# A change to a kernel

A Trainium2 kernel in raw Bass. Each change is traced through the code before it is run; then its result is given, and at the end why.

## The inputs

From the reference program:

~~~python
D_MODEL = 1024
BATCH = 1
SEQ = 256
DEPTH = 2
DEC_BATCH = 8
DEC_SEQ = 8
PAST_LEN = 1024
PAGE_SIZE = 128
N_A = DEPTH // 2
N_B = DEPTH - N_A
GLA_HEADS = 4
GLA_DK = D_MODEL // 2
GLA_DV = D_MODEL
GLA_DKH = GLA_DK // GLA_HEADS
GLA_DVH = GLA_DV // GLA_HEADS
GLA_GATE_RANK = 16
GLA_GATE_TAU = 16.0
GLA_CHUNK = 64
GLA_IN = 2 * GLA_DK + 2 * GLA_DV + GLA_GATE_RANK
FOX_HEADS = 8
FOX_HD = D_MODEL // FOX_HEADS
FOX_DIM = FOX_HEADS * FOX_HD
FOX_BLOCK_Q = 128
FOX_BF_MIN = 2.0
FOX_BF_MAX = 12.0
KV_OUT = 2 * FOX_DIM + FOX_HEADS
N_EXPERTS = 64
TOP_K = 8
N_GROUPS = 8
TOPK_GROUPS = 4
D_EXPERT = 256
D_SHARED = 256
ROUTED_SCALE = 2.5
EXPERT_BLOCK = 128
DEEPNORM_ALPHA = (2 * DEPTH) ** 0.25
DEEPNORM_BETA = (8 * DEPTH) ** -0.25
LN_EPS = 1e-5
RMS_EPS = 1e-6
kernel_name = 'yoco_gla_fox_moe_decoder_step'
~~~

The reference program's inputs, by name, type and shape:

~~~text
x_prompt: float32 [1, 256, 1024]
x_sample: float32 [8, 8, 1024]
c_prompt: float32 [1, 1024]
c_sample: float32 [8, 1024]
state_gla: float32 [1, 8, 4, 128, 256]
cache_k: float32 [80, 128, 8, 128]
cache_v: float32 [80, 128, 8, 128]
cache_logf: float32 [80, 128, 8]
page_table: int32 [8, 8]
gla_w_in: float32 [1, 1024, 3088]
gla_w_a2: float32 [1, 16, 512]
gla_b_a: float32 [1, 512]
gla_norm_g: float32 [1, 256]
gla_w_o: float32 [1, 1024, 1024]
kv_w_mod: float32 [1024, 2048]
kv_b_mod: float32 [2048]
kv_w: float32 [1024, 2056]
fox_b_f: float32 [8]
fox_w_q: float32 [1, 1024, 1024]
fox_w_o: float32 [1, 1024, 1024]
ada_w: float32 [2, 1024, 6144]
ada_b: float32 [2, 6144]
ln_g: float32 [2, 2, 1024]
ln_b: float32 [2, 2, 1024]
router_w: float32 [2, 1024, 64]
router_bias: float32 [2, 64]
exp_w_gate: float32 [2, 64, 1024, 256]
exp_w_up: float32 [2, 64, 1024, 256]
exp_w_down: float32 [2, 64, 256, 1024]
sh_w_gate: float32 [2, 1024, 256]
sh_w_up: float32 [2, 1024, 256]
sh_w_down: float32 [2, 256, 1024]
~~~

## The kernel

This version passes the check below. Parts that the changes do not touch are left out, as marked.

~~~python
from contextlib import ExitStack
import concourse.bass as bass
import numpy as np
from concourse import mybir
F32 = mybir.dt.float32
I32 = mybir.dt.int32
ALU = mybir.AluOpType
ACT = mybir.ActivationFunctionType
AX = mybir.AxisListType.X
ds = bass.ds
P = 128
D = 1024
KT = D // P
SEQ, DB, DT = 256, 8, 8
# ... lines 15 to 19 left out
ST = 2
# ... lines 21 to 27 left out
NE, TOPK, NG, TOPG, FE = 64, 8, 8, 4, 256
# ... lines 29 to 37 left out
NOBODY = 1 << 13
NEG = -1e30
# ... lines 40 to 50 stand in the diff
             ("gate_m", 0): 10, ("shift_a", 1): 12, ("scale_a", 1): 14, ("gate_a", 1): 16, ("shift_m", 1): 18,
             ("scale_m", 1): 20, ("gate_m", 1): 22, ("shift_kv", 1): 24, ("scale_kv", 1): 26}
class BankRing:
    def __init__(self, sem, name, banks, jobs, fixed={}):
        self.banks, self.at, self.so_far = banks, {}, {}
        counts, turns = [0] * len(banks), 0
        for job in jobs:
            k = fixed[job] if job in fixed else turns % len(banks)
            turns += job not in fixed
            assert job not in self.at
            self.at[job] = (counts[k], k)
            counts[k] += 1
            self.so_far[job] = tuple(counts)
        self.full = [sem(f"{name}_full{n}") for n in range(len(banks))]
        self.free = [sem(f"{name}_free{n}") for n in range(len(banks))]
    def bank(self, job):
        return self.banks[self.at[job][1]]
    def wait_free(self, eng, job):
        n, k = self.at[job]
        if n:
            eng.wait_ge(self.free[k], n)
    def wait_full(self, eng, job):
        n, k = self.at[job]
        eng.wait_ge(self.full[k], n + 1)
    def is_full(self, job):
        return self.full[self.at[job][1]]
    def is_free(self, job):
        return self.free[self.at[job][1]]
    def wait_freed(self, eng, job):
        n, k = self.at[job]
        eng.wait_ge(self.free[k], n + 1)
    def wait_drained(self, eng, job):
        for k, n in enumerate(self.so_far[job]):
            if n:
                eng.wait_ge(self.free[k], n)
class Steps:
    def __init__(self, eng, sem):
        self.eng, self.sem, self.base, self.n = eng, sem, 0, 0
# ... lines 89 to 91 left out
    def settle(self):
        self.eng.wait_ge(self.sem, self.base + self.n)
# ... lines 94 to 96 left out
class WeightRing:
    def __init__(self):
        self.pos, self.loads, self.owner, self.items = 0, [0] * UNITS, [None] * UNITS, {}
    def take(self, key, units, freed_by, loads=1):
        if self.pos + units > UNITS:
            self.pos = 0
        u = self.pos
        self.pos = (u + units) % UNITS
        waits = {}
        for k in range(u, u + units):
            for s, n in self.owner[k] or ():
                waits[s.name] = (s, max(n, waits.get(s.name, (s, 0))[1]))
            self.owner[k] = freed_by if isinstance(freed_by, list) else [freed_by]
        self.loads[u] += loads
        self.items[key] = (u, self.loads[u], list(waits.values()))
    def at(self, unit):
        self.pos = unit
# ... lines 114 to 150 left out
def hybrid_trunk_step(nc, W, O):
    ctx = ExitStack()
    sems = {}
    def sem(name):
        if name not in sems:
            sems[name] = ctx.enter_context(nc.semaphore(name))
        return sems[name]
# ... lines 158 to 161 left out
    def dram(ap, offset, dims):
        return bass.AP(tensor=ap.tensor, offset=offset, ap=dims)
    with ctx:
        mod_d = scratch("mod_d", [ADA_N // 2 * 32, D])[:, :]
# ... lines 166 to 182 left out
        before = sb("before", [P, P])
# ... lines 184 to 196 left out
        cT = sb("cT", [P, KT, 32])
        ada_bias = sb("ada_bias", [P, 4, P])
        ada_out = sb("ada_out", [P, 4, P])
# ... lines 200 to 214 left out
        psum = [ctx.enter_context(nc.psum_tensor(f"bank{i}", [P, 512], F32)) for i in range(8)]
# ... lines 216 to 330 left out
        def ring_pair(unit):
            return ring[:, unit:unit + 2, :].rearrange("p a (c n) -> p (a c) n", n=512)
        def key_page(j):
            return ring[:, 4 + j // 2, j % 2 * D:(j % 2 + 1) * D]
        def value_page(j):
            return ring[:, j // 2, j % 2 * D:(j % 2 + 1) * D]
        def state_of(t):
            return (upto64, after64, group64, 2) if t < ST else (upto8, after8, group8, 8)
        def sample_ada(b):
# ... lines 340 to 346 stand in the diff
        for b in range(DB):
# ... lines 348 to 351 left out
            fox_dve += ["og_done"] * (b >= 1) + ["p_max_ready", "p_norm_ready", "pt_dve"] + ["sc_half"] * (2 * (b + 1 < DB))
            fox_dve += ["p_max_ready", "p_norm_ready"] + ["max_ready"] * (2 * (b + 1 < DB)) + ["kn_ready"] * (b + 2 < DB)
            fox_dve += ["og_ready"] * 2
        fox_pe += ["ogT_full"]
        fox_dve += ["og_done"]
        events = {
# ... lines 358 to 363 left out
            "dve_event": ["ada_added"] * (FIRST_ADA + ADA_AFTER[0])
            + ["z_neg_ready", "la_ready"]
            + sum([["ada_added"] * ADA_AFTER[j] + ["z_neg_ready", "la_ready"] * (j < 3) for j in (1, 2, 3)], [])
            + (["qd_ready", "kd_ready", "ke_ready", "kdT_ready", "ada_added", "att_ready", "ada_added"]
# ... lines 368 to 374 stand in the diff
            for n, e_name in enumerate(order):
# ... lines 376 to 378 left out
        def wait(eng, event, n):
            eng.wait_ge(sem(owner_of[event]), counts[event][n - 1])
# ... lines 381 to 391 left out
        plan_jobs += [("fox_wo", j, t) for t in range(3) for j in range(2)]
        plan_jobs += [("comb", 1, t) for t in range(3)]
        lin = BankRing(sem, "lin", [0, 1, 5], plan_jobs,
                       {**{("w_in", j, t): 2 for j in range(GLA_FIRST, W_IN_N // 512) for t in range(3)},
                        **{("fox_wo", j, t): (2 * t + j) % 3 for j in range(2) for t in range(3)}})
        stages = ["gla", "gla_o", "moe0", "kv", "fox", "moe1"]
        turn_jobs = [("lf",)]
        for s in stages:
            turn_jobs += [(s, t, half) for t in range(3) for half in range(2)]
# ... lines 401 to 408 stand in the diff
        wr = WeightRing()
        h_full, y_full = sem("h_full"), sem("y_full")
        s_full, v_used, fo_full = sem("s_full"), sem("v_used"), sem("fo_full")
        def plan():
            ada = 0
            for _ in range(FIRST_ADA):
                wr.take(("ada", ada), 2, last_use(adas, ada))
                ada += 1
            for j in range(GLA_FIRST):
                wr.take(("w_in", j), 2, last_use(lin, ("w_in", j, 2)))
                for _ in range(ADA_AFTER[j]):
                    wr.take(("ada", ada), 2, last_use(adas, ada))
                    ada += 1
# ... lines 422 to 428 stand in the diff
            for j in range(2):
                wr.take(("gla_wo", j), 2, last_use(lin, ("gla_wo", j, 2)))
# ... lines 431 to 439 stand in the diff
                wr.take(("pairs", n), 2, [(sem("pairs_used"), n + 1), by_pe], loads=0)
            for j in (2, 3):
                wr.take(("kv", j), 2, last_use(lin, ("kv", j, 2)))
            for j in range(2):
                wr.take(("kv", j), 2, last_use(lin, ("k", 4 * j + 3)))
            for j in range(2):
                wr.take(("w_q", j), 2, last_use(lin, ("w_q", 4 * j + 3)))
            wr.at(0)
            for half in range(2):
                wr.take(("fox_v", half), 2, (fo_full, GROUPS), loads=0)
            for half in range(2):
                wr.take(("fox_k", half), 2, (s_full, PAGES * (DB - 1) + 4 * half + 4), loads=0)
            wr.take(("fox_sc",), 1, (fo_full, GROUPS), loads=0)
            wr.at(4)
            for j in range(2):
                wr.take(("fox_wo", j), 2, last_use(lin, ("fox_wo", j, 2)))
# ... lines 456 to 458 left out
        def weights_landed(eng, key):
            unit, fills, _ = wr.items[key]
# ... lines 461 to 467 stand in the diff
        def over_blocks(eng, body):
            def listed_at(j):
                return eng.value_load(ov_idx[0:1, j if isinstance(j, slice) else ds(j, 1)], min_val=0, max_val=1023)
            def rest():
                with eng.Fori(0, OVER_GROUPS) as group:
                    head = listed_at(group * 8 + OVER_PEELED)
                    with eng.If(head < 512):
                        with eng.Fori(0, 8) as k:
                            j = group * 8 + k + OVER_PEELED
                            col = listed_at(j)
                            with eng.If(col < 512):
# ... lines 479 to 499 left out
        def lin_pieces(job, t):
            bank = psum[lin.bank(job)]
# ... lines 502 to 513 left out
        def _(sp):
            def free_units(key):
                for s, n in wr.items[key][2]:
                    sp.wait_ge(s, n)
# ... lines 518 to 526 stand in the diff
                off = b.offset + j * 512
                sp.dma_start(ada_bias[:, n % 4, :],
                             dram(b, off, [[P, 4], [0, 32], [1, P]])).then_inc(sem(f"ada_bias{n % 4}"), 16)
            def load_linear(key, ap, j):
                unit = free_units(key)
                sp.dma_start(ring[:, unit:unit + 2, :].rearrange("p a n -> p (a n)"), ap[j]).then_inc(unit_full[unit], 16)
            def load_shared(l):
# ... lines 534 to 537 left out
                sp.wait_ge(sem("u_ready"), 3 * (stages.index(stage) + 1))
# ... lines 539 to 541 left out
                sp.dma_start(sh_down[:, :, :], W["sh_w_down"][l].rearrange("(f p) n -> p f n", f=2))\
                  .then_inc(sem("shared_loaded"), 16)
            def load_expert(l, e, s):
                sp.dma_start(ring[:, 3 * s:3 * s + 2, :].rearrange("p a n -> p (a n)"),
                             W["exp_w"][l, ds(e, 1)].rearrange("o p n -> p (o n)")[:, 0:2 * UNIT])\
                  .then_inc(unit_full[3 * s], 16)
            def load_down(l, e, s):
                sp.dma_start(ring[:, 3 * s + 2, :],
                             W["exp_w"][l, ds(e, 1)].rearrange("o p n -> p (o n)")[:, 2 * UNIT:3 * UNIT])\
# ... lines 551 to 556 stand in the diff
                    load_down(l, e, e)
                base = l * NE
# ... lines 559 to 563 left out
                    load_down(l, e, s)
                with sp.Fori(1, NE // 3) as i:
# ... lines 566 to 571 stand in the diff
                sp.dma_start(key_page(j), W["cache_k"][ds(page, 1)].rearrange("o p n -> (o p) n"))\
                  .then_inc(sem(f"k_landed{j}"), 16)
            def load_values(j, page):
                sp.dma_start(value_page(j), W["cache_v"][ds(page, 1)].rearrange("o p n -> (o p) n"))\
# ... lines 576 to 586 left out
            for n in range(FIRST_ADA):
                load_ada(n)
            n = FIRST_ADA
            for j in range(GLA_FIRST):
                load_linear(("w_in", j), W["gla_w_in"], j)
                for _ in range(ADA_AFTER[j]):
                    load_ada(n)
# ... lines 594 to 603 stand in the diff
            for j in range(2):
                load_linear(("w_q", j), W["fox_w_q"], j)
# ... lines 606 to 613 left out
            load_linear(("fox_wo", 0), W["fox_w_o"], 0)
# ... lines 615 to 620 left out
        def _(pool):
# ... lines 622 to 685 left out
            run.do(pool.tensor_copy(ov_code[:, :], ov_code[:, :].bitcast(I32)))
            run.settle()
# ... lines 688 to 701 stand in the diff
                run.run(pool.memset(xg[:, :, :], 0.0))
            def gather(s, landed):
# ... lines 704 to 714 left out
            def experts(l):
                base = l * NE
                wait(pool, "index_ready", l + 1)
# ... lines 718 to 725 left out
                        pool.wait_ge(sem("yi_ready"), e + base)
                        scatter((s + 2) % 3, sem(f"y_stored{(s + 2) % 3}"))
# ... lines 728 to 733 stand in the diff
                    for s in range(3):
# ... lines 735 to 773 left out
                pool.nop().then_inc(sem("pairs_stored"), 1)
# ... lines 775 to 780 stand in the diff
            run.do(pool.memset(qz[:, :, :, :], 0.0))
# ... lines 782 to 784 left out
            pool.wait_ge(sem("u_ready"), 3 * (stages.index("fox") + 1))
# ... lines 786 to 823 left out
        def u_ready(eng, stage, t):
            eng.wait_ge(sem("u_ready"), 3 * SI[stage] + t + 1)
        @block.scalar
        def _(act):
# ... lines 828 to 830 left out
            act.dma_start(ln[0:1, 0, :], W["c_prompt"]).then_inc(sem("c_loaded"), 16)
            act.dma_start(ln[1:9, 0, :], W["c_sample"]).then_inc(sem("c_loaded"), 16)
            act.dma_start(page_col[:, :], W["page_table"].rearrange("b (n o) -> (b n) o", o=1))\
               .then_inc(sem("page_col_loaded"), 16)
            def load_mod(n, dst, name, l, landed):
                c = MOD_CHUNK[(name, l)]
                mod_wait(act, c)
                mod_wait(act, c + 1)
                at = c // 2 * 32 * D
                act.dma_start(dst[:, 0, :], dram(mod_d, at, [[0, P], [1, D]])).then_inc(landed, 16)
# ... lines 841 to 849 left out
            def load_norm(l, sub):
                for i, w in enumerate((W["ln_g"], W["ln_b"])):
                    act.dma_start(ln[:, i, :], row(w[l, sub], D)).then_inc(sem("gate_loaded"), 16)
            def turned_tile(stage, t):
                t0, r = TILES[t]
                for half in range(2):
                    job = (stage, t, half)
                    turn.wait_full(act, job)
                    act.copy(uT[:, 4 * half:4 * half + 4, t0:t0 + r],
                             psum[turn.bank(job)][:, :].rearrange("p (c n) -> p c n", c=4)[:, :, 0:r])\
                       .then_inc(turn.is_free(job), 1)
# ... lines 861 to 876 left out
            for t in range(2):
                act.dma_start(x[:, t, :], W["x_prompt"][0, t * P:(t + 1) * P, :]).then_inc(sem("x_loaded"), 16)
            act.dma_start(x[0:64, 2, :], W["x_sample"].rearrange("b t d -> (b t) d")).then_inc(sem("x_loaded"), 16)
            act.dma_start(w_small[:, :, 0:RANK], W["gla_w_in_rest"][0].rearrange("p (c n) -> p c n", c=KT)).then_inc(small, 16)
            act.dma_start(w_a2[:, :], W["gla_w_a2"][0]).then_inc(small, 16)
            turn.wait_full(act, ("lf",))
            act.copy(lf_pages[:, 0, :].rearrange("p (j h b) -> p h b j", j=PAGES, h=FH),
                     psum[turn.bank(("lf",))][:, :].rearrange("p (h b j) -> p h b j", h=FH, b=DB))\
               .then_inc(turn.is_free(("lf",)), 1)
            act.dma_start(b_a[:, :], row(W["gla_b_a"], GD)).then_inc(small, 16)
            act.dma_start(norm_g[:, :], row(W["gla_norm_g"], GV)).then_inc(small, 16)
            act.dma_start(b_f[:, :], row(W["fox_b_f"], FH)).then_inc(small, 16)
            act.dma_start(pages[:, :], W["page_table"].rearrange("(o b) n -> o (b n)", o=1)).then_inc(small, 16)
            for n in range(2):
                lin.wait_full(act, ("suf", n))
                act.copy(mgate[0:64, 1, n * 512:(n + 1) * 512], psum[lin.bank(("suf", n))][0:64, :])\
                   .then_inc(lin.is_free(("suf", n)), 1)
            lin.wait_drained(act, ("suf", 1))
            act.dma_start(bias_d, mgate[0:64, 1, :]).then_inc(sem("bias_stored"), 16)
            def w_in_out(j, t):
# ... lines 897 to 900 left out
                ins.then_inc(lin.is_free(job), 1)
# ... lines 902 to 907 left out
            for j in range(GLA_FIRST):
                for t in range(3):
# ... lines 910 to 919 left out
                    ins.then_inc(lin.is_free(job), 1)
                if j == 0:
# ... lines 922 to 925 left out
                    act.dma_start(r_bias[:, :], row(W["router_bias"][0], NE)).then_inc(sem("router_loaded"), 16)
# ... lines 927 to 932 left out
            def load_state(b):
                act.dma_start(state[b].rearrange("p (h e) -> p h e", h=GH),
                              W["state_gla"][0, b].rearrange("h d e -> d h e")).then_inc(sem(f"state_loaded{b}"), 16)
# ... lines 936 to 1035 left out
            def experts(l):
                base = l * NE
                def y_out(e, s, n_stored):
# ... lines 1039 to 1041 left out
                    act.copy(y_sb[:, s, :], psum[3 + s][:, :]).then_inc(sem("y_ready"), 1)
# ... lines 1043 to 1057 left out
                if l == 0:
                    wait(act, "weighed", 1)
# ... lines 1060 to 1070 left out
                for e in range(60, 64):
                    one(e, e % 3, 0)
                    if e == NE - 2:
                        wait(act, "over_ready", l + 1)
# ... lines 1075 to 1078 left out
            def load_over_weights(l, j):
                col = act.value_load(ov_idx[0:1, ds(j, 1)], min_val=0, max_val=1023)
                with act.If(col < 512):
                    e = act.value_load(ov_e[0:1, ds(j, 1)], min_val=0, max_val=NE - 1)
                    act.dma_start(ring[:, 3:6, :].rearrange("p a n -> p (a n)"),
                                  W["exp_w"][l, ds(e, 1)].rearrange("o p n -> p (o n)")).then_inc(sem(f"over_w{l}"), 16)
# ... lines 1085 to 1096 left out
                act.wait_ge(sem("y_stored1"), 16 * Y_STORED[l][1])
                over_blocks(act, body)
# ... lines 1099 to 1104 stand in the diff
                                  dram(pair_d, (t0 * TOPK + 4 * half) * D, [[TOPK * D, r], [1, 4 * D]]))\
                       .then_inc(sem(f"pairs_loaded{n}"), 16)
# ... lines 1107 to 1114 left out
            def v_out(j, t):
# ... lines 1116 to 1122 left out
                ins.then_inc(lin.is_free(job), 1)
                lin.wait_freed(act, job)
                out = O["v_prompt" if t < ST else "v_sample"].rearrange("b t h d -> (b t) (h d)")
                at = t0 if t < ST else 0
# ... lines 1127 to 1136 left out
            for h in range(FH):
                if h == 2:
                    wait(act, "lf_neg_ready", 1)
# ... lines 1140 to 1145 left out
                act.copy(kTs[:, h, :], psum[lin.bank(job)][:, SEQ:TOK]).then_inc(lin.is_free(job), 1)
# ... lines 1147 to 1151 left out
            wait(act, "lf_ready", 1)
# ... lines 1153 to 1155 left out
            wait(act, "f_ready", 1)
# ... lines 1157 to 1159 left out
            for h in range(FH):
                lin.wait_full(act, ("w_q", h))
                act.activation(qT[:, h, :], psum[lin.bank(("w_q", h))][:, 0:TOK], ACT.Copy, scale=HD ** -0.5)\
                   .then_inc(lin.is_free(("w_q", h)), 1)
# ... lines 1164 to 1167 left out
            act.dma_start(r_bias[:, :], row(W["router_bias"][1], NE)).then_inc(sem("router_loaded"), 16)
# ... lines 1169 to 1226 left out
        def _(dve):
            run = Steps(dve, sem("dve_step"))
            stt, tt, ts = dve.scalar_tensor_tensor, dve.tensor_tensor, dve.tensor_scalar
# ... lines 1230 to 1244 stand in the diff
                dst, cols = (mshift, mscale)[n // 2], slice(n % 2 * 512, n % 2 * 512 + 512)
# ... lines 1246 to 1249 left out
            def modulate_tile(n, t):
# ... lines 1251 to 1253 left out
                run.run(stt(u[0:r, t, :], side(mscale, t), 1.0, x[0:r, t, :], ALU.add, ALU.mult))
                tt(u[0:r, t, :], u[0:r, t, :], side(mshift, t), ALU.add).then_inc(sem("u_ready"), 1)
# ... lines 1256 to 1290 left out
            def residual(n, name, mod):
                dve.wait_ge(sem("gate_loaded"), 16 * 4 * (n + 1))
                for t in range(3):
                    r = tile_rows(t)
                    for j in range(2):
# ... lines 1296 to 1301 left out
                        ins.then_inc(lin.is_free(job), 1)
# ... lines 1303 to 1318 left out
            def log_decay(t):
# ... lines 1320 to 1322 left out
                run.run(tt(z, psum[7][0:r, :], b_a[0:r, :], ALU.add))
# ... lines 1324 to 1326 left out
                ts(z, z, 1.0 / TAU, None, ALU.mult).then_inc(signal("la_ready"), 1)
# ... lines 1328 to 1334 stand in the diff
                if j < 3:
                    log_decay(j)
            def gate_tile(t):
# ... lines 1338 to 1340 left out
                tt(u[0:r, t, :], u[0:r, t, :], gs[0:r, t, :], ALU.mult).then_inc(sem("u_ready"), 1)
            wait(dve, "la_ready", 3)
            for t in range(3):
# ... lines 1344 to 1346 left out
                tt(q[0:r, t, :], q[0:r, t, :], e_cum[0:r, :], ALU.mult).then_inc(signal("qd_ready"), 1)
                tt(kd[0:r, :], k[0:r, t, :], kd[0:r, :], ALU.mult).then_inc(signal("kd_ready"), 1)
                wait(dve, "e_end_ready", t + 1)
                wait(dve, "kd_ready", t + 1)
                tt(k[0:r, t, :], k[0:r, t, :], e_end[0:r, :], ALU.mult).then_inc(signal("ke_ready"), 1)
# ... lines 1352 to 1408 left out
            def choose(l):
# ... lines 1410 to 1437 left out
                tt(sel[:, :, :], by_tile(beaten), by_tile(allowed), ALU.not_equal).then_inc(signal("chosen"), 1)
# ... lines 1439 to 1452 left out
            def moe_front(l):
# ... lines 1454 to 1459 left out
                list_rows(run, listed, tab2).then_inc(signal("tab2_ready"), 1)
# ... lines 1461 to 1463 left out
                dve.nop().then_inc(turn.is_free(job), 1)
                dve.nop().then_inc(signal("index_ready"), 1)
# ... lines 1466 to 1469 left out
            def find_overflow():
# ... lines 1471 to 1479 left out
                ts(ov_e[0:1, :], ov_idx[0:1, :], NE - 1, None, ALU.bitwise_and).then_inc(signal("over_ready"), 1)
# ... lines 1481 to 1508 left out
            def experts(l):
# ... lines 1510 to 1515 left out
                def rows_returned(e, s):
                    dve.wait_ge(sem("y_ready"), e + (base + 1))
# ... lines 1518 to 1528 left out
                def keep(t):
                    r = tile_rows(t)
                    run.run(stt(u[0:r, t, :], side(mgate, t), 1.0, ysh[0:r, t, :], ALU.add, ALU.mult))
                    run.run(stt(x[0:r, t, :], x[0:r, t, :], ALPHA, u[0:r, t, :], ALU.mult, ALU.add))
                def one(e, s, first=False, fetch=True, turn_next=True):
# ... lines 1534 to 1536 left out
                    tt(hs[:, s, :], sil[:, s, :], psum[s][:, P:2 * P], ALU.mult).then_inc(sem("h_ready"), 1)
# ... lines 1538 to 1540 left out
                        rows_turned(e + 1, (s + 1) % 3)
                    if not first:
# ... lines 1543 to 1548 stand in the diff
                    with dve.Fori(first, last) as i:
                        for s in range(3):
# ... lines 1551 to 1554 left out
                for e in range(15, 60):
# ... lines 1556 to 1560 left out
                    elif e == 17:
                        weigh(l)
                        dve.nop().then_inc(signal("weighed"), 1)
# ... lines 1564 to 1583 left out
            def overflow(l):
                done = sem(f"over_dve{l}")
                def body(j):
# ... lines 1587 to 1589 left out
                    tt(hs[:, 1, :], sil[:, 1, :], psum[1][:, P:2 * P], ALU.mult).then_inc(done, 1)
# ... lines 1591 to 1593 left out
            def combine(l, mod=None):
                for t in range(3):
# ... lines 1596 to 1616 left out
                    stt(u[0:r, t, 512:1024], gate[:, 512:1024], 1.0, psum[lin.bank(job)][0:r, :], ALU.add, ALU.mult)\
                        .then_inc(lin.is_free(job), 1)
                    run.settle()
                    lin.wait_freed(dve, job)
                    run.run(tt(x[0:r, t, :], x[0:r, t, :], u[0:r, t, :], ALU.add))
# ... lines 1622 to 1628 left out
                        normed_tile(2 * l + 1, t)
                    dve.wait_ge(sem("ln_done"), 3 * (2 * l + 1) + 3)
# ... lines 1631 to 1636 stand in the diff
            wait(dve, "lf_full", 1)
            run.do(dve.memset(lf[:, :, :], 0.0))
            run.do(dve.memset(lf_t[:, :, :], 0.0))
            run.settle()
            for t in range(3):
                r = tile_rows(t)
                run.do(tt(lf[0:r, t, :], psum[(2, 6, 7)[t]][0:r, 0:FH], b_f[0:r, :], ALU.add))
            run.settle()
            stt(lf_t[:, :, :], lf[:, :, :], -1.0, lf[:, :, :], ALU.mult, ALU.min).then_inc(signal("lf_neg_ready"), 1)
            wait(dve, "lf_log_ready", 1)
            stt(lf[:, :, :], lf[:, :, :], 0.0, lf_t[:, :, :], ALU.min, ALU.subtract).then_inc(signal("lf_ready"), 1)
# ... lines 1648 to 1653 left out
            dve.nop().then_inc(signal("f_ready"), 1)
            wait(dve, "fT_full", 1)
            dve.tensor_copy(fT, psum[7][0:FH, 0:SEQ]).then_inc(signal("fT_ready"), 1)
# ... lines 1657 to 1729 left out
            def new_scores(g):
# ... lines 1731 to 1734 left out
                stt(sc[s][:, PAST:], psum[7][:, s * DT:(s + 1) * DT], fqc[:, g:g + 1], new_bias[:, s * DB + b, :],
                    ALU.add, ALU.add).then_inc(sem("sc_ready"), 1)
# ... lines 1737 to 1774 left out
        def _(pe):
            mm = pe.matmul
            def turn_tile(stage, t):
                r = tile_rows(t)
                u_ready(pe, stage, t)
                for half in range(2):
# ... lines 1781 to 1786 left out
                    ins.then_inc(turn.is_full(job), 1)
# ... lines 1788 to 1791 left out
            def product(job, t, unit):
                t0, r = TILES[t]
                lin.wait_free(pe, job)
                for c in range(KT):
                    for cols, out in lin_pieces(job, t):
                        ins = mm(out, uT[:, c, t0:t0 + r], ring_pair(unit)[:, c, cols],
                                 start=(c == 0), stop=(c == KT - 1), skip_group_check=(t == ST))
                ins.then_inc(lin.is_full(job), 1)
            def linear(name, j):
                unit = weights_landed(pe, (name, j))
                for t in range(3):
                    product((name, j, t), t, unit)
            def projection(name):
                units = [weights_landed(pe, (name, j)) for j in range(2)]
                for t in range(3):
                    for j in range(2):
# ... lines 1808 to 1820 stand in the diff
                ins = pe.transpose(psum[7][:, c * 16:c * 16 + 9], ln[0:9, 1, c:D:KT], ident[0:9, 0:9])
            ins.then_inc(signal("c_turned"), 1)
            wait(pe, "cT_ready", 1)
            def spread_rows(n):
                wait(pe, "ada_added", n + 1)
                if n:
                    pe.wait_ge(sem("row_taken"), n)
                for i in range(4):
                    cols = slice(i * P, (i + 1) * P)
                    mm(psum[6][:, cols], row_of[:, i, :], ada_out[:, n % 4, :], start=True, stop=True)
# ... lines 1831 to 1833 left out
            def suffix(n):
# ... lines 1835 to 1841 left out
                ins.then_inc(lin.is_full(("suf", n)), 1)
# ... lines 1843 to 1847 left out
            for h in range(FH):
                ins = pe.transpose(psum[turn.bank(("lf",))][:, h * 64:(h + 1) * 64], mgate[0:64, 0, h:D:FH],
                                   ident[0:64, 0:64])
            ins.then_inc(turn.is_full(("lf",)), 1)
            ada(2)
# ... lines 1853 to 1855 left out
            ada(3)
            spread_rows(2)
            spread_rows(3)
# ... lines 1859 to 1865 stand in the diff
                    pe.wait_ge(sem("small_loaded"), 16 * SMALL_LOADS)
                    for c in range(KT):
                        ins = mm(psum[7][0:RANK, 0:TOK], w_small[:, c, 0:RANK], uT[:, c, :],
                                 start=(c == 0), stop=(c == KT - 1))
                    ins.then_inc(signal("alr_full"), 1)
                for _ in range(ADA_AFTER[j]):
                    ada(next(ada_left))
# ... lines 1873 to 1882 left out
            for t, (t0, r) in enumerate(TILES):
# ... lines 1884 to 1939 left out
                else:
                    for b in range(DB):
# ... lines 1942 to 1950 left out
                        for h in range(GH):
                            ins = update(h, kem[b % 2][0:64, h * GK:(h + 1) * GK], v[0:64, t, h * GV:(h + 1) * GV],
                                         bank=3 * (b % 2))
                        ins.then_inc(signal("upd_full"), 1)
                        if b == 0:
# ... lines 1956 to 1962 stand in the diff
            def output(t):
                turn.wait_drained(pe, ("gla_o", t, 1))
                for j in range(2):
                    product(("gla_wo", j, t), t, units[j])
# ... lines 1967 to 1972 left out
            def moe_front(l):
# ... lines 1974 to 1988 left out
                wait(pe, "chosen", l + 1)
# ... lines 1990 to 1992 left out
                for t in range(3):
                    r = tile_rows(t)
                    mm(psum[7][:, 0:NE], ones[0:r, :], sel[0:r, t, :], start=(t == 0), stop=(t == 2))
                wait(pe, "selT_ready", l + 1)
                mm(psum[7][0:NE, NE:NE + TOK], before[0:NE, 0:NE], selT, start=True, stop=True)\
                    .then_inc(signal("order_full"), 1)
# ... lines 1999 to 2004 stand in the diff
                pe.transpose(psum[turn.bank(job)][:, 0:NE], tab2.rearrange("e h r -> e (h r)"), ident[0:NE, 0:NE])\
                    .then_inc(turn.is_full(job), 1)
            def shared_part(l, step, t):
                t0, r = TILES[t]
                n = 3 * l + t
                if step == 0:
                    wait(pe, "weighed", l + 1)
# ... lines 2012 to 2055 left out
            def experts(l):
                base = l * NE
                loads = [[wr.items[(kind, l, s)][1] for s in range(3)] for kind in ("gate_up", "down")]
                def rows(e, s, i, fresh=False):
                    pe.wait_ge(sem(f"xg_full{s}"), (i + (Y_STORED[l - 1][s] if l else 0) + 1) * 16)
                    if not fresh:
                        pe.wait_ge(sem("y_ready"), e + (base - 2))
                    turn_rows(s, sem("xT_full"))
                def one(e, s, i, fresh=False, last=False):
# ... lines 2065 to 2072 left out
                    turn_hidden(s, sem("hT_full"))
                    pe.wait_ge(unit_full[3 * s + 2], (i + loads[1][s]) * 16)
# ... lines 2075 to 2080 stand in the diff
                with pe.Fori(1, SHARED_FROM) as i:
                    for s in range(3):
# ... lines 2083 to 2096 left out
            def overflow(l):
                done = sem(f"over_pe{l}")
                def body(j):
                    pe.wait_ge(sem(f"over_xg{l}"), j * 16 + 16)
                    pe.wait_ge(sem("y_ready"), NE * (l + 1) - 2)
# ... lines 2102 to 2110 left out
            def combine(l):
                wait(pe, "diag_ready", l + 1)
                wait(pe, "over_placed", l + 1)
                pe.wait_ge(sem("y_ready"), NE * (l + 1))
                for t in range(3):
# ... lines 2116 to 2118 left out
                    for half in range(2):
                        n = 2 * t + half
                        pe.wait_ge(sem(f"pairs_loaded{n}"), 16 * (l + 1))
                        for j in range(4):
                            ends = dict(start=(half + j == 0), stop=(half == 1 and j == 3))
                            mm(psum[(2, 6, 7)[t]][0:r, 0:512 - COMB_DVE], diag[t][:, 4 * half + j, :],
                               y_pairs[n][0:r, j, COMB_DVE:512], **ends)
                            ins = mm(psum[lin.bank(job)][0:r, :], diag[t][:, 4 * half + j, :],
                                     y_pairs[n][0:r, j, 512:1024], **ends)
                        ins.then_inc(lin.is_full(job) if half else sem("pairs_half"), 1)
# ... lines 2129 to 2134 stand in the diff
                turn.wait_drained(pe, ("kv", t, 1))
                for c in range(KT):
                    ins = mm(psum[(2, 6, 7)[t]][0:r, 0:FH], uT[:, c, t0:t0 + r], w_small[:, c, 0:FH],
# ... lines 2138 to 2144 left out
            def head_product(name, h):
                j, i = divmod(h, 4)
                unit = weights_landed(pe, ("kv" if name == "k" else name, j))
# ... lines 2148 to 2152 left out
                ins.then_inc(lin.is_full(job), 1)
# ... lines 2154 to 2161 left out
            wait(pe, "lf_ready", 1)
# ... lines 2163 to 2165 left out
            mm(psum[7][0:64, 64:64 + FH], upto8[:, :], lf[0:64, 2, :], start=True, stop=True).then_inc(signal("f_full"), 1)
            wait(pe, "f_ready", 1)
# ... lines 2168 to 2170 left out
            for h in range(FH):
                if h == 2:
                    wait(pe, "fT_ready", 1)
# ... lines 2174 to 2348 left out
~~~

## The check

Each version is built for the chip and then run in the instruction-level simulator with its race detector on. The run must end, and the outputs must be finite and agree with the reference within bounds. A version can fail by a data race, a semaphore race, a deadlock, NaN or inf, wrong values, a read of memory that it has not written, or a refusal by the build. The simulator fills memory that was never written with NaN and refuses most reads of bytes that still belong to an earlier tile. The race detector takes semaphore waits and drains, with what follows from them, as order. Queue order serves between TensorE's matmuls and transposes, except in the row-tile case below; on another engine it does not order a compute instruction's write after an earlier compute instruction's read, whatever the distance. It also counts as data races, when nothing orders them, two engines on one PSUM bank and 32-partition quadrant, reads included; two matmuls from different row tiles of one tiling mode into one bank and quadrant; and two Pool instructions in which different Q7 cores both read or both write the same 16 partitions, the cores being counted from each operand's start partition. A wait on an engine's compute instruction covers its earlier compute instructions. Most reads of SBUF or PSUM bytes last written under another tensor's name are refused, padding included.

## Change 1, to the kernel above

~~~diff
--- before.py
+++ after.py
@@ -40,11 +40,15 @@
 ADA_N = 28
 W_IN_N = 3072
 FIRST_ADA = 4
+ADA_GLA = ADA_N - 4
+ADA_CHUNK = list(range(20)) + list(range(24, ADA_N)) + list(range(20, 24))
+FRONT_ADA = [24, 27]
+OVER_ADA = [25, 26]
 ADA_DIRECT = 4
 GLA_FIRST = 4
 ADA_AFTER = [2] * GLA_FIRST
 ADA_IN_TILE = 5
-ADA_IN_SAMPLE = ADA_N - FIRST_ADA - sum(ADA_AFTER) - 2 * ADA_IN_TILE
+ADA_IN_SAMPLE = ADA_GLA - FIRST_ADA - sum(ADA_AFTER) - 2 * ADA_IN_TILE
 UNIT = 2048
 UNITS = 9
 MOD_CHUNK = {("shift_a", 0): 0, ("scale_a", 0): 2, ("gate_a", 0): 4, ("shift_m", 0): 6, ("scale_m", 0): 8,
@@ -340,7 +344,7 @@
             return int(1 <= b <= ADA_IN_SAMPLE - 2)
         moe_pe = ["router_full", "selT_full", "order_full"] + ["sh_gu_full", "sh_turned", "sh_down_full"] * 3 + ["over_turned"]
         moe_act = ["sigmoid_ready", "selT_ready"] + ["sh_silu", "sh_hT_ready", "sh_out"] * 3
-        moe_dve = ["chosen", "tab2_ready", "index_ready", "over_ready", "weighed"]
+        moe_dve = ["chosen", "tab2_ready", "index_ready", "ada_added", "over_ready", "weighed"]
         moe_dve += ["sh_hidden"] * 3 + ["diag_ready", "over_listed", "over_placed"]
         fox_pe, fox_act = ["table_full"] * 4, []
         fox_dve = ["table_ready", "kn_ready"] + ["sc_half"] * 2 + ["max_ready"] * 2 + ["kn_ready"]
@@ -368,7 +372,7 @@
                + ["prompt_state_ready", "ada_added"] * 2 + ["ada_added"]) * 2
             + ["qd_ready", "kd_ready", "ke_ready", "kdT_ready", "ada_added", "att_ready", "ada_added"]
             + ["kem_ready"] + sum([["kem_ready"] * (b < DB - 1) + ["sup_ready"] + ["ada_added"] * sample_ada(b)
-                                   for b in range(DB)], []) + moe_dve + ["lf_neg_ready", "lf_ready", "f_ready", "fT_ready"] + fox_dve + moe_dve,
+                                   for b in range(DB)], []) + moe_dve + ["ada_added"] * len(OVER_ADA) + ["lf_neg_ready", "lf_ready", "f_ready", "fT_ready"] + fox_dve + moe_dve,
         }
         counts, owner_of = {}, {}
         for s_name, order in events.items():
@@ -401,8 +405,11 @@
             if s in ("moe0", "moe1"):
                 turn_jobs += [("places", int(s[-1]))]
         turn = BankRing(sem, "turn", [3, 4], turn_jobs)
-        alone = [n for n in range(ADA_N) if not FIRST_ADA <= n < FIRST_ADA + sum(ADA_AFTER)]
-        adas = BankRing(sem, "ada", [2, 6], range(ADA_N), {n: 0 for n in alone})
+        alone = [n for n in range(ADA_GLA) if not FIRST_ADA <= n < FIRST_ADA + sum(ADA_AFTER)]
+        adas = BankRing(sem, "ada", [2, 6], range(ADA_GLA), {n: 0 for n in alone})
+        late = BankRing(sem, "late", [5], range(ADA_GLA, ADA_N))
+        def ada_banks(n):
+            return adas if n < ADA_GLA else late
         def last_use(ring_of_banks, job):
             n, k = ring_of_banks.at[job]
             return (ring_of_banks.full[k], n + 1)
@@ -422,7 +429,7 @@
             for j in range(GLA_FIRST, W_IN_N // 512):
                 wr.at(2 * (j - GLA_FIRST))
                 wr.take(("w_in", j), 2, last_use(lin, ("w_in", j, 2)))
-            for n in range(ada, ADA_N):
+            for n in range(ada, ADA_GLA):
                 wr.at(4 + 2 * ((n - ada) % 2))
                 wr.take(("ada", n), 2, last_use(adas, n))
             wr.at(0)
@@ -431,9 +438,16 @@
             def moe(l):
                 wr.at(0)
                 for e in range(NE):
+                    if e == 2:
+                        wr.at(7)
+                        wr.take(("ada", FRONT_ADA[l]), 2, last_use(late, FRONT_ADA[l]))
+                        wr.at(6)
                     wr.take(("gate_up", l, e), 2, (h_full, NE * l + e + 1))
                     wr.take(("down", l, e), 1, (y_full, NE * l + e + 1))
             moe(0)
+            for n, unit in zip(OVER_ADA, (7, 0)):
+                wr.at(unit)
+                wr.take(("ada", n), 2, last_use(late, n))
             wr.at(0)
             for n in range(2, 6):
                 by_pe = (sem("pairs_half"), n // 2 + 1) if n % 2 == 0 else last_use(lin, ("comb", 0, n // 2))
@@ -461,7 +475,9 @@
             eng.wait_ge(unit_full[unit], 16 * fills)
             return unit
         def mod_wait(eng, chunk):
-            eng.wait_ge(sem(f"ada_stored{chunk % 4}"), 16 * (chunk // 4))
+            stored_ada(eng, ADA_CHUNK.index(chunk))
+        def stored_ada(eng, n):
+            eng.wait_ge(sem(f"ada_stored{n % 4}"), 16 * (n // 4))
         mods = ["gla", "moe0", "kv", "fox", "moe1"]
         gates = ["gate_a0", "gate_m0", "gate_a1", "gate_m1"]
         NSUB = 4
@@ -518,9 +534,10 @@
                 return wr.items[key][0]
             def load_ada(n):
                 unit = free_units(("ada", n))
-                w = W["ada_w"][n] if n < 24 else W["kv_w_mod"][n - 24]
-                b = W["ada_b"][n // 12] if n < 24 else W["kv_b_mod"]
-                j = n % 12
+                c = ADA_CHUNK[n]
+                w = W["ada_w"][c] if c < 24 else W["kv_w_mod"][c - 24]
+                b = W["ada_b"][c // 12] if c < 24 else W["kv_b_mod"]
+                j = c % 12
                 sp.dma_start(ring[:, unit:unit + 2, :].rearrange("p a n -> p (a n)"), w).then_inc(unit_full[unit], 16)
                 if n >= 4:
                     adas.wait_drained(sp, n - 4)
@@ -551,6 +568,8 @@
                   .then_inc(unit_full[3 * s + 2], 16)
             def load_experts(l):
                 for e in range(3):
+                    if e == 2:
+                        load_ada(FRONT_ADA[l])
                     free_units(("gate_up", l, e))
                     load_expert(l, e, e)
                     free_units(("down", l, e))
@@ -566,6 +585,9 @@
                     for s in range(3):
                         steady(i * 3 + s, s)
                 steady(NE - 1, 0)
+                if l == 0:
+                    for n in OVER_ADA:
+                        load_ada(n)
             def page_at(b, j):
                 return sp.value_load(pages[0:1, ds(b * PAGES + j, 1)], min_val=0, max_val=W["cache_k"].shape[0] - 1)
             def load_keys(j, page):
@@ -594,10 +616,10 @@
                     n += 1
             for j in range(GLA_FIRST, W_IN_N // 512):
                 load_linear(("w_in", j), W["gla_w_in"], j)
-            for n in range(n, ADA_N):
-                if n >= ADA_N - 2:
-                    load_linear(("gla_wo", n - ADA_N + 2), W["gla_w_o"], n - ADA_N + 2)
+            for n in range(n, ADA_GLA):
                 load_ada(n)
+            for j in range(2):
+                load_linear(("gla_wo", j), W["gla_w_o"], j)
             load_experts(0)
             for j in (2, 3, 0, 1):
                 load_linear(("kv", j), W["kv_w"], j)
@@ -688,14 +710,15 @@
             pool.nop().then_inc(sem_const, 1)
             def store_ada(n):
                 wait(pool, "ada_added", n + 1)
-                pool.dma_start(dram(mod_d, n // 2 * 32 * D + n % 2 * 512, [[P, 4], [D, 32], [1, P]]),
+                c = ADA_CHUNK[n]
+                pool.dma_start(dram(mod_d, c // 2 * 32 * D + c % 2 * 512, [[P, 4], [D, 32], [1, P]]),
                                ada_out[:, n % 4, :]).then_inc(sem(f"ada_stored{n % 4}"), 16)
             before_clear = FIRST_ADA + sum(ADA_AFTER) + 2 * ADA_IN_TILE - 2
             for n in range(ADA_DIRECT, before_clear):
                 store_ada(n)
             wait(pool, "o_full", 2)
             pool.memset(qz_all[:, :], 0.0).then_inc(sem("qz_cleared"), 1)
-            for n in range(before_clear, ADA_N):
+            for n in range(before_clear, ADA_GLA):
                 store_ada(n)
             def dispatch(l):
                 pool.wait_ge(sem("u_ready"), 3 * (stages.index(f"moe{l}") + 1))
@@ -728,6 +751,7 @@
                 pool.wait_ge(sem("xi_ready"), base + 3)
                 for e in range(3):
                     gather(e, sem(f"xg_full{e}"))
+                store_ada(FRONT_ADA[l])
                 for e in range(3):
                     one(e, e, first=(e == 0))
                 with pool.Fori(1, 20) as i:
@@ -775,6 +799,8 @@
             dispatch(0)
             experts(0)
             overflow(0)
+            for n in OVER_ADA:
+                store_ada(n)
             pool.wait_ge(sem("ln_done"), 3 * 2)
             run.run(pool.memset(selneg, -1.0))
             triangle(selneg, ALU.is_equal, 0, [[-1, FH], [0, P]], 1)
@@ -1099,6 +1125,8 @@
             def load_pairs(l):
                 act.wait_ge(sem("pairs_stored"), l + 1)
                 for n in range(6):
+                    if l == 0 and n == 2:
+                        late.wait_full(act, OVER_ADA[-1])
                     t, half = divmod(n, 2)
                     t0, r = TILES[t]
                     act.dma_start(y_pairs[n][0:r, :, :],
@@ -1230,15 +1258,15 @@
             def side(m, t):
                 return m[0:tile_rows(t), 0 if t < ST else 1, :]
             def add_ada(n):
-                adas.wait_full(dve, n)
+                ada_banks(n).wait_full(dve, n)
                 dve.wait_ge(sem(f"ada_bias{n % 4}"), 16 * (n // 4 + 1))
                 if n >= 4 + ADA_DIRECT:
-                    mod_wait(dve, n - 4)
+                    stored_ada(dve, n - 4)
                 elif n >= 4:
                     dve.wait_ge(sem("row_full"), n - 3)
-                tt(ada_out[:, n % 4, :], psum[adas.bank(n)][:, 0:P], ada_bias[:, n % 4, :], ALU.add)\
-                    .then_inc(adas.is_free(n), 1)
-                adas.wait_freed(dve, n)
+                tt(ada_out[:, n % 4, :], psum[ada_banks(n).bank(n)][:, 0:P], ada_bias[:, n % 4, :], ALU.add)\
+                    .then_inc(ada_banks(n).is_free(n), 1)
+                ada_banks(n).wait_freed(dve, n)
                 dve.nop().then_inc(signal("ada_added"), 1)
             def take_rows(n):
                 dve.wait_ge(sem("row_full"), n + 1)
@@ -1328,7 +1356,7 @@
             dve.wait_ge(sem("small_loaded"), 16 * SMALL_LOADS)
             dve.wait_ge(sem("consts_ready"), 2)
             dve.wait_ge(sem("bias_stored"), 16)
-            ada_left = iter(range(FIRST_ADA, ADA_N))
+            ada_left = iter(range(FIRST_ADA, ADA_GLA))
             for j in range(GLA_FIRST):
                 for _ in range(ADA_AFTER[j]):
                     add_ada(next(ada_left))
@@ -1543,6 +1571,7 @@
                         rows_returned(e - 1, (s + 2) % 3)
                 for e in range(3):
                     rows_wanted(e, e)
+                add_ada(FRONT_ADA[l])
                 norm_rest(l)
                 rows_turned(0, 0)
                 def many(first, last):
@@ -1631,6 +1660,8 @@
             moe_front(0)
             experts(0)
             overflow(0)
+            for n in OVER_ADA:
+                add_ada(n)
             combine(0, 2)
             turn.wait_full(dve, ("kv", 2, 1))
             modulate(3)
@@ -1808,13 +1839,13 @@
                         product((name, j, t), t, units[j])
             def ada(n):
                 unit = weights_landed(pe, ("ada", n))
-                adas.wait_free(pe, n)
+                ada_banks(n).wait_free(pe, n)
                 for c in range(KT):
                     for i in range(4):
-                        ins = mm(psum[adas.bank(n)][32 * i:32 * i + 32, 0:P], cT[:, c, :],
+                        ins = mm(psum[ada_banks(n).bank(n)][32 * i:32 * i + 32, 0:P], cT[:, c, :],
                                  ring_pair(unit)[:, c, i * P:(i + 1) * P], start=(c == 0), stop=(c == KT - 1),
                                  tile_position=(0, 32 * i), skip_group_check=True)
-                ins.then_inc(adas.is_full(n), 1)
+                ins.then_inc(ada_banks(n).is_full(n), 1)
             pe.wait_ge(sem("consts_ready"), 1)
             wait(pe, "c_silu", 1)
             for c in range(KT):
@@ -1859,7 +1890,7 @@
             suffix(1)
             pe.wait_ge(sem("consts_ready"), 2)
             turn_stage("gla")
-            ada_left = iter(range(FIRST_ADA, ADA_N))
+            ada_left = iter(range(FIRST_ADA, ADA_GLA))
             for j in range(GLA_FIRST):
                 linear("w_in", j)
                 if j == 0:
@@ -1956,7 +1987,7 @@
                             gate_product(GLA_FIRST + 1, t)
                         elif sample_ada(b):
                             ada(next(ada_left))
-            adas.wait_drained(pe, ADA_N - 1)
+            adas.wait_drained(pe, ADA_GLA - 1)
             wait(pe, "sup_ready", DB)
             lin.wait_drained(pe, ("w_in", GLA_FIRST + 1, 2))
             units = [weights_landed(pe, ("gla_wo", j)) for j in range(2)]
@@ -1999,6 +2030,8 @@
                 for t, (t0, r) in enumerate(TILES):
                     mm(psum[6][0:r, TOK + t * NE:TOK + (t + 1) * NE], selT[:, t0:t0 + r], before[0:NE, 0:NE],
                        start=True, stop=True)
+                lin.wait_drained(pe, ("fox_wo" if l else "gla_wo", 1, 2))
+                ada(FRONT_ADA[l])
                 wait(pe, "tab2_ready", l + 1)
                 job = ("places", l)
                 turn.wait_free(pe, job)
@@ -2075,6 +2108,7 @@
                     pe.wait_ge(sem("hT_ready"), e + (base + 1))
                     down(s, ring[:, 3 * s + 2, :].rearrange("p (f n) -> p f n", f=2), y_full)
                 wait(pe, "index_ready", l + 1)
+                late.wait_freed(pe, FRONT_ADA[l])
                 rows(0, 0, 0, fresh=True)
                 for e in range(3):
                     one(e, e, 0, fresh=(e < 2))
@@ -2129,6 +2163,10 @@
             moe_front(0)
             experts(0)
             overflow(0)
+            pe.wait_ge(sem("y_ready"), NE)
+            for n in OVER_ADA:
+                ada(n)
+            late.wait_drained(pe, OVER_ADA[-1])
             combine(0)
             def forget_gates(t):
                 t0, r = TILES[t]
~~~

### Trace

1. Hunks, in order.
- Constants: ADA_GLA=24, load order ADA_CHUNK, FRONT_ADA=[24,27], OVER_ADA=[25,26], ADA_IN_SAMPLE from 6 to 2.
- Event lists: one `ada_added` in `moe_dve`, two after the first `moe_dve`.
- Rings: `adas` shrinks to 24 jobs; new `late` ring on PSUM bank 5.
- Weight plan: ada 24/27 at units 7,8 before expert 2; ada 25 at 7,8 and ada 26 at 0,1 after moe 0.
- `mod_wait` goes through `ADA_CHUNK.index`; new `stored_ada`.
- SP: chunk mapping, new load places, gla_wo after the adas. Pool: store address by chunk, new store places.
- Act: `load_pairs` waits on `late` before n=2.
- DVE and PE: `ada_banks`, new `add_ada` and `ada` calls, drains around bank 5.

2. Chunk numbers. ADA_CHUNK has 20+4+4=28 entries: n=0..19 maps to 0..19, n=20..23 to 24..27, n=24..27 to 20..23. Loading takes `W["ada_w"][c]` for c<24, else `kv_w_mod[c-24]`; `j = c % 12` gives 8..11 for c=20..23 and 0..3 for c=24..27, as before. The store uses c for its place in mod_d. Source and destination agree.

3. Event counts. In the GLA part: 4 + 8 + 2*5 = 22, then two in the sample list around `att_ready`. `sample_ada(b)` needs 1 <= b <= 0, so it gives none. The total is 24 = ADA_GLA. The 25th `ada_added` stands after `index_ready`; DVE does `add_ada(24)` after `moe_front` and before `norm_rest`, ahead of `over_ready` and `weighed`. The 26th and 27th follow `over_placed`, as `add_ada` follows `overflow(0)`. The 28th is in the second `moe_dve`, n=27. Pool's `wait(pool, "ada_added", n + 1)` meets 25, 26, 27, 28 in that order.

4. Store semaphores. n=24 uses `ada_stored0`; stores to it are n=4,8,...,24, six of them, 96 = 16*(24//4). n=27 on semaphore 3: 7,...,27, again 96. DVE's `stored_ada(dve, n - 4)` before writing slot n%4 waits for n=20 to finish (80) before 24 can be produced, so two stores on one semaphore never overlap. Does any `mod_wait` come too early to be satisfied? The kv chunks 24..27 are now n=20..23, stored by Pool before `dispatch(0)`. scale_m 1 needs n=24,25, stored around MoE 0. gate_m 1 needs n=26,27, and 27 is stored only in MoE 1 after the gathers. If Act asks for gate_m 1 before its `selT_ready` of layer 1, PE never reaches `ada(27)` and all stop. Act's call is in left-out lines. `load_norm` shares `gate_loaded` with the gate loads, and `norm_rest(l)` on DVE apparently still uses the old norm weights inside `experts`, which suggests a call after the front. It stays open, with no printed line showing a cycle.

5. Bias slots. `adas.wait_drained(sp, n - 4)` with n=24..27 asks for jobs 20..23, all in `adas`. That is the DVE read of the same slot. `ada_bias{n%4}` wait 16*(n//4+1)=112 for 24: loads n=0,4,...,24 are seven. It closes.

6. Ring, moe 0. gla_wo takes 0-3 after w_in 4,5, and SP's order (adas, then gla_wo) matches the plan. Experts 0 and 1 take 0-5. `wr.at(7)` gives ada 24 units 7,8; owner of 7 is ada 23 (units 6,7: (23-12)%2=1). `wr.at(6)` then gives expert 2 units 6,7 waiting for late_full>=1, and its down unit 8 likewise. The position wraps to 0, so expert 3 returns to unit 0. PE reads `unit_full[6]` and `unit_full[8]` for slot 2, while ada increments `unit_full[7]` only, so the Fori counts are intact.

7. Could SP stall? Order: expert 0, 1, ada 24, expert 2. Experts 0 and 1 wait for gla_wo products, which PE issues before `moe_front(0)`. Expert 2 waits for `ada(24)`, which PE does before the `tab2_ready` wait. No cycle. For layer 1: unit 7 belongs to fox_wo 1 (6,7) and unit 8 to fox_sc with (fo_full, GROUPS); both are met before `moe_front(1)` on PE.

8. Ring, end of moe 0. ada 25 at 7,8 waits for expert 62's h_full 63 and y_full 63; ada 26 at 0,1 waits for h_full 64 of expert 63. Overflow weights go to `ring[:, 3:6]`, disjoint. The pairs n=2..5 then occupy 0..7, written by Act's queue. Act waits `late.wait_full(act, 26)`, count 3, before n=2; that matmul's completion covers ada 25's read of unit 7 too. Unit 8 is next written as fox_sc; if DVE writes it, it has itself waited for late_full 2. `unit_full[0]` gains one increment, after expert 63's weights were consumed, and `loads` counts it.

9. Bank 5, front. lin uses [0,1,5]; `lin.wait_drained(pe, ("gla_wo", 1, 2))` or fox_wo covers every earlier reader of bank 5. `ada` writes four column strips at K=128: column tiles in separate quadrants, no differing row tiles. Experts next use bank 5 as `psum[3 + s]` with s=2; `late.wait_freed(pe, FRONT_ADA[l])` stands before `rows(0, ...)`, so DVE's read is over. Does DVE reach that read without PE's rows? `add_ada` comes before `rows_turned(0, 0)`, and after `rows_wanted` only, whose body is left out. The printed order gives no dependence on experts.

10. Bank 5, after overflow. Expert 62's output is copied by Act; `pe.wait_ge(sem("y_ready"), NE)` covers that copy. ada 25 waits late_free>=1, ada 26 >=2, then `wait_drained` >=3 stands before `combine(0)` can write a lin bank 5. The overflow output's bank is in a left-out line. For n=27 the wait_free is >=3, already met.

11. Deadlock round the over adas. Pool signals `pairs_stored` in `overflow`, before `store_ada(25)`. Act waits for pairs_stored, then late_full 3, which needs PE, SP and DVE's free 2. DVE's `add_ada(25)` and `add_ada(26)` wait for stores 21 and 22, long done. PE's `combine` needs pairs only after its adas. No circle.

12. Pool in experts: `store_ada(24)` after three gathers waits for DVE's add, which needs PE's ada; PE needs gathered rows only later. Free. `before_clear` is 4+8+10-2=20, so range(20,24) follows the clear, all produced.

13. Liveness of cT, ada_bias and ada_out into MoE and fox: each is its own `sb(...)`. Whether a left-out view reuses their bytes cannot be seen.

14. Weighing. Every printed count, owner and bank hand-over closes. The riskiest new access is `ada` writing bank 5 between lin and the expert outputs, closed by `lin.wait_drained`, `late.wait_freed` and the `y_ready` wait. What remains is the unseen place of Act's gate_m 1 load (a hang) and an unseen alias of cT. The forecast is a pass.

Verdict before the run: it passes the check (chance of passing: 75 in 100).

### Result

The version passed the check. It also gave the right result on a Trainium2 chip.

## Why change 1 passed

A near version deadlocked:

~~~text
DeadlockException: Deadlock detected!
simulate(): machine quiescent with 5 timeline(s) still parked — deadlock:
  Core 0: PE waits for SP, SP waits for PE.
  The program has branches, so an instruction said to be still to come may never run.
  Core 0: PE is stuck at I-8725 (EventSemaphore, just before kernel.py:1845): unit_full6 (Sem129) is 144 and must be >= 160. SP I-167 (DMACopy, kernel.py:541) would add 16, but comes 1 instruction after I-165, where SP is stuck; 6 more instructions would add to it.
[cut]
~~~

From that version to this one:

~~~diff
--- before.py
+++ after.py
@@ -618,7 +618,7 @@
                 load_linear(("w_in", j), W["gla_w_in"], j)
             for n in range(n, ADA_GLA):
-                if n >= ADA_GLA - 2:
-                    load_linear(("gla_wo", n - ADA_GLA + 2), W["gla_w_o"], n - ADA_GLA + 2)
                 load_ada(n)
+            for j in range(2):
+                load_linear(("gla_wo", j), W["gla_w_o"], j)
             load_experts(0)
             for j in (2, 3, 0, 1):
~~~

The easiest place to break was SP's load order. `gla_wo` 1 sits in units 2 and 3 and waits for the last use of `("w_in", 5, 2)`, a product that PE issues in the sample loop, in `gate_product(GLA_FIRST + 1, t)`. The new loop loads all of `range(n, ADA_GLA)` first and `gla_wo` after it, so no ada load that PE needs before that product stands behind that wait (adas 24 to 27, loaded later, are wanted only after it).

The near version put `gla_wo` 1 before `load_ada(23)`. By the `dve_event` list, adas 22 and 23 fall around `att_ready`, before the sample loop's `kem_ready`. So PE needs ada 23 first and SP needs the later w_in product first.

The message fits. Ada 23 uses unit 6, since (23-12)%2=1, and PE is stuck there with `unit_full6` at 144 against 160. SP I-167, the ada DMA, is still to come after I-165. The message does not name I-165's semaphore, but the code leaves only the wait on the w_in 5 full count: a stall at `gla_wo` 0 would have stopped PE at ada 22 in unit 4, and ada 23's own units wait for ada 21, which PE had already used.

Before the change the same interleaving stood at n=26 and 27, adas of the sample loop with b=3 and 4 (`ADA_IN_SAMPLE` was 6). The gate product stands under `if b == 0:`, ahead of `elif sample_ada(b)`, so it was already issued by then. The rule comes from the code: SP runs its waits and loads in program order.

The trace in hindsight. The forecast was right. Steps 7 to 10, on the unit owners and bank 5, carried it, and their counts stand. The place where the near version hung was not traced: step 1 records "gla_wo after the adas", step 6 checks it only against the plan, and step 7 begins at the experts. So step 14's "Every printed count, owner and bank hand-over closes" rests on an unwalked order. Steps 4, 9, 10 and 13 leaned on left-out lines: Act's gate_m 1 load, the body of `rows_wanted`, the overflow bank, and aliases of cT. The pass settles that none of these fails the check; the chip run gave the right result too.

To carry over. When a change shortens a list of loads but another load is interleaved a fixed distance from its end, compare that load's free-wait with the consumer's issue order at the new position.
